# A change to a kernel

A Trainium2 kernel in raw Bass. Each change is traced through the code before it is run; then its result is given, and at the end why.

## The inputs

From the reference program:

~~~python
D_MODEL = 1024
BATCH = 1
SEQ = 256
DEPTH = 2
PLE_DIM = 256
ROPE_THETA = 10000.0
EPS = 1e-6
NEG_INF = -1e30
HEAD_DIM = 64
A_HEADS = 8
A_KV_GROUPS = 2
A_CMP_LEN = 32
A_CMP_STRIDE = 16
A_CMP_HIDDEN = 256
A_SEL_LEN = 64
A_TOPK = 16
A_WINDOW = 512
A_Q_CHUNK = 128
A_FORCE_BONUS = 1e4
B_HEADS = 8
B_KV_HEADS = 2
B_WINDOW = 128
B_BLOCK = 128
C_HEADS = 8
C_Q_RANK = 256
C_KV_RANK = 256
C_NOPE = 64
C_ROPE = 32
C_V = 64
C_Q_BLOCK = 128
D_FF = int(math.ceil(8 * D_MODEL / 3 / 256)) * 256
A_Q = A_HEADS * HEAD_DIM
A_KV = A_KV_GROUPS * HEAD_DIM
A_GATES = A_HEADS * 3
B_Q = B_HEADS * HEAD_DIM
B_KV = B_KV_HEADS * HEAD_DIM
IN_SIZES = (A_Q, A_KV, A_KV, A_KV, A_KV, A_KV, A_KV, A_GATES, B_Q, B_KV, B_KV, C_Q_RANK, C_KV_RANK, C_ROPE)
IN_COLS = sum(IN_SIZES)
A_OUT = A_HEADS * HEAD_DIM
B_OUT = B_HEADS * HEAD_DIM
C_OUT = C_HEADS * C_V
MEM_LEN = 256
CONV_WIDTH = 4
SSD_D_INNER = D_MODEL
SSD_HEAD_DIM = 64
SSD_HEADS = SSD_D_INNER // SSD_HEAD_DIM
SSD_GROUPS = 2
def setup_inputs(seed=0):
    out = dict(first_inputs(seed))
    for name, value in second_inputs(seed + 1).items():
        if name != "x":
            out[name + "_2"] = value
    return out
def setup_inputs(seed=0):
    import zlib
    import numpy as np
    out = dict(_drawn_inputs(seed))
    spreads = {}
    factors = {'a_cmp_pos_k': 5.27,
     'b_sinks': 5.005,
     'c_q_norm': 5.286,
     'c_kv_norm': 3.265,
     'ple_norm': 3.438,
     'norm_xattn_2': 8.0,
     'norm_mem_2': 8.0,
     'norm_ffn_2': 7.651,
     'norm_final_2': 8.698,
     'ssd_conv_b_2': 3.256,
     'ssd_norm_2': 4.419,
     'ml_conv_b_2': 4.407,
     'ml_i_bias_2': 64.0,
     'ml_norm_2': 7.428,
     'hgrn_lb_logits_2': 8.0,
     'hgrn_norm_2': 6.205}
    for name, (base, spread) in spreads.items():
        noise = np.random.default_rng([zlib.crc32(name.encode()), seed]).standard_normal(out[name].shape)
        drawn = base * np.exp(spread * noise) if base else spread * noise
        out[name] = __import__('jax').numpy.asarray(drawn.astype(out[name].dtype))
    for name, factor in factors.items():
        out[name] = (out[name] * factor).astype(out[name].dtype)
    return out
~~~

## The kernel

This version passes the check below. Parts that the changes do not touch are left out, as marked.

~~~python
from contextlib import ExitStack, contextmanager
import numpy as np
import concourse.bass as bass
from concourse import mybir
F32 = mybir.dt.float32
F32R = mybir.dt.float32r
I32 = mybir.dt.int32
U32 = mybir.dt.uint32
ALU = mybir.AluOpType
ACT = mybir.ActivationFunctionType
AX = mybir.AxisListType.X
P = 128
D = 1024
KT = D // P
T = 256
# ... lines 16 to 19 left out
HD = 64
BLK = 512
CHUNK_BLOCKS = 4
CHUNK = BLK * CHUNK_BLOCKS
ARENA = 28600
SLOTS = 8
BATCHES = 20
N_CMP = (T - 32) // 16 + 1
# ... lines 28 to 43 left out
    at, out = 0, {}
# ... lines 45 to 74 left out
        self.eng, self.sem, self.n = eng, sem, 0
# ... lines 76 to 83 left out
class Linear:
    def __init__(self, k, n, chunk0, group0):
        self.k, self.n, self.chunk0, self.group0 = k, n, chunk0, group0
    def chunk_ends(self, block):
        return block % CHUNK_BLOCKS == CHUNK_BLOCKS - 1 or block == self.k * self.n - 1
class Split:
    HIGH_SLOTS = 3
    def __init__(self, k, ph, start, without=0, quarters=False, ready={}):
        self.k, self.ph, self.quarters = k, ph, quarters
        self.first, self.last = ph.first_chunk + len(ready), k.next_chunk - without
# ... lines 94 to 98 left out
    def chunk_high(self, act, v):
        k, c = self.k, v - self.first
        k.wait_chunk(act, v)
        if c >= self.HIGH_SLOTS and v not in self.home:
            old = v - self.HIGH_SLOTS
            act.wait_ge(k.ring_free[old % SLOTS], k.uses_before(old) + 1)
        act.activation(self.high_of(v), k.ring[:, v % SLOTS, :], ACT.Copy).then_inc(self.ph.sem("chunk_high"), 1)
    def chunk_low(self, dve, v):
        k, c = self.k, v - self.first
        dve.wait_ge(self.ph.sem("chunk_high"), c + 1)
        whole = k.ring[:, v % SLOTS, :]
# ... lines 110 to 119 left out
    def quarter(self, i):
        return slice(i * BLK, (i + 1) * BLK)
    def quarters_high(self, act, quarters):
        for i in quarters:
            if i == 0:
                self.k.wait_chunk(act, self.first)
            whole = self.k.ring[:, self.first % SLOTS, :]
# ... lines 127 to 129 left out
    def quarters_low(self, dve, quarters):
        for i in quarters:
# ... lines 132 to 136 left out
            dve.tensor_tensor(self.k.ring_low[slot][:, cols], self.k.ring[:, slot, cols], self.high[:, 0, cols].bitcast(F32), ALU.subtract
# ... lines 138 to 153 left out
    def upto(self, part, lin, n, ahead):
        end = min(lin.chunk0 + -(-(n + 1) * lin.k // CHUNK_BLOCKS) + ahead, self.last)
        begin, self.done[part] = self.done[part], max(end, self.done[part])
        return range(begin, end)
    def parts(self, v, block):
        cols = slice(block % CHUNK_BLOCKS * BLK, (block % CHUNK_BLOCKS + 1) * BLK)
# ... lines 160 to 176 left out
    def sem(self, what):
        if what not in self.sems:
            self.sems[what] = self.kern.nc.alloc_semaphore(name=f"{self.name}_{what}_{self.kern.n_phases}")
        return self.sems[what]
# ... lines 181 to 198 left out
class Kernel:
    def __init__(self, nc, dram, stack):
# ... lines 201 to 205 left out
        def sb(name, shape, dt=F32):
            return stack.enter_context(nc.sbuf_tensor(name, shape, dt))
# ... lines 208 to 210 left out
        self.ring, ring_offset = sb_placed("ring", [P, SLOTS, CHUNK])
# ... lines 212 to 215 left out
        self.ident = sb("ident", [P, P])
# ... lines 217 to 234 left out
        self.ring_free = [stack.enter_context(nc.semaphore(f"ring_free{s}")) for s in range(SLOTS)]
# ... lines 236 to 288 left out
    def load_ahead(self, sp, ph, first=None, end=None):
        end = self.next_chunk if end is None else end
        for v in range(ph.first_chunk if first is None else first, end):
# ... lines 292 to 304 left out
            sp.wait_ge(self.ring_free[s], uses)
            sp.dma_start(self.ring[:, s, :], self.dram["stream"][source]
                         ).then_inc(self.ring_full[s], 16)
        if self.layer is not None and end == CHUNKS_1:
            for a in range(max(CHUNKS_1 + SLOTS, VIRTUAL_1), VIRTUAL_1 + SLOTS):
                s = a % SLOTS
                sp.wait_ge(self.ring_free[s], (self.layer + 1) * USES_1[s])
                sp.dma_start(self.ring[:, s, :], self.dram["stream"][(self.layer + 1) * CHUNKS_1 + (a - VIRTUAL_1)]
                             ).then_inc(self.ring_full[s], 16)
    def linear_tok(self, pe, ph, lin, xT, widths=None, split=None, turned=None, between={}):
        for n in range(lin.n):
            self.linear_group(pe, ph, lin, xT, False, widths, split, n, turned, between)
    def linear_T(self, pe, ph, lin, xT, split=None, turned=None, between={}):
        for n in range(lin.n):
            self.linear_group(pe, ph, lin, xT, True, None, split, n, turned, between)
    def linear_group(self, pe, ph, lin, xT, feature_major, widths, split, n, turned=None, between={}):
# ... lines 321 to 324 left out
        for k in range(lin.k):
# ... lines 326 to 330 left out
            v = lin.chunk0 + block // CHUNK_BLOCKS
# ... lines 332 to 335 left out
            else:
                if block % CHUNK_BLOCKS == 0:
                    self.wait_chunk(pe, v)
                passes = [(xT, self.ring[:, v % SLOTS, (block % CHUNK_BLOCKS) * BLK:(block % CHUNK_BLOCKS + 1) * BLK])]
            if feature_major:
                for f in range(4):
                    for i, (x, w) in enumerate(passes):
                        last = pe.matmul(self.ps[:, 2 * pair + f // 2, (f % 2) * T:(f % 2 + 1) * T],
                                         w[:, f * P:(f + 1) * P], x[:, k, :], start=(k == 0 and i == 0 and f % 2 == 0),
                                         stop=(k == lin.k - 1 and i == len(passes) - 1 and f % 2 == 1),
                                         skip_group_check=True)
# ... lines 347 to 352 left out
            if lin.chunk_ends(block) and k < lin.k - 1:
                last.then_inc(self.ring_free[v % SLOTS], 1)
        last.then_inc(ph.sem("pair_done"), 1)
    def linear_piece(self, pe, ph, lin, x, n, ks, fs, turned, done, toks=slice(0, T), frees=None, first=None, after=0):
# ... lines 357 to 362 left out
        for k in ks:
# ... lines 364 to 366 left out
            v = lin.chunk0 + block // CHUNK_BLOCKS
            self.wait_chunk(pe, v)
            w = self.ring[:, v % SLOTS, block % CHUNK_BLOCKS * BLK:(block % CHUNK_BLOCKS + 1) * BLK]
            for f in fs:
                last = pe.matmul(self.ps[:, 2 * pair + f // 2, (f % 2) * T + toks.start:(f % 2) * T + toks.stop], w[:, f * P:(f + 1) * P],
                                 x[:, k, toks], start=(k == 0 and f % 2 == 0), stop=(k == lin.k - 1 and f % 2 == 1), skip_group_check=True)
            if frees and lin.chunk_ends(block) and k < lin.k - 1:
                last.then_inc(self.ring_free[v % SLOTS], 1)
        if ks[-1] == lin.k - 1 and done:
            last.then_inc(ph.sem(done), 1)
    def take(self, eng, ph, lin, n, release=True):
# ... lines 378 to 380 left out
        if release and lin.chunk_ends(block):
            eng.sem_inc(self.ring_free[(lin.chunk0 + block // CHUNK_BLOCKS) % SLOTS], 1)
        pair = g % 2
        return self.ps[:, 2 * pair:2 * pair + 2, :], ph.sem(f"pair_free{pair}")
    def keep_busy(self, pe, bank, count):
        for _ in range(count):
            pe.matmul(self.ps[:, bank, 0:2 * P], self.ident[:], self.causal[:], start=True, stop=True)
    def transposes(self, pe, ph, name, groups, banks):
        for i, group in enumerate(groups):
            if i >= len(banks):
                pe.wait_ge(ph.sem(f"{name}_copied"), i - len(banks) + 1)
            for src, col in group:
                p, f = src.shape[0], int(np.prod(src.shape[1:]))
                last = pe.transpose(self.ps[0:f, banks[i % len(banks)], col:col + p], src, self.ident[0:p, 0:p])
# ... lines 395 to 400 left out
    def rstd_vector_before(self, dve, ph, link, ss, ms, width, tag=""):
        ins = dve.tensor_scalar(ms, ss, 1.0 / width, EPS, ALU.mult, ALU.add)
        ins.then_inc(ph.sem("mean_ready" + tag), 1)
    def rstd_scalar(self, act, ph, link, ms, y, tag="", turn=1):
        act.wait_ge(ph.sem("mean_ready" + tag), turn)
        act.activation(y, ms, ACT.Sqrt).then_inc(ph.sem("rough_ready" + tag), 1)
    def rstd_vector_after(self, dve, ph, link, ms, y, t, tag="", turn=1):
# ... lines 408 to 413 left out
class Turned:
    def __init__(self, ph, sources, parts, diag=None, tag="mix_"):
# ... lines 416 to 421 left out
    def turn(self, pe):
# ... lines 423 to 426 left out
        for j in range(self.groups):
            if j >= 4:
                pe.wait_ge(self.split_ready, 2 * (j - 4) + 2)
            for i in (2 * j, 2 * j + 1):
                tile, f = self.sources[i // KT][0], i % KT
                for m in range(MT):
                    out, x = self.bank(i)[:, m * P:(m + 1) * P], tile[:, m, f * P:(f + 1) * P]
                    if self.diag is None:
                        last = pe.transpose(out, x, self.kern.ident[:])
# ... lines 436 to 449 left out
class Norm(Turned):
    def __init__(self, ph, x, gain, parts, diag, junk=None, tag="norm_", stat=0):
        super().__init__(ph, [(x, gain)], parts, diag[:, 0:MT * P].rearrange("p (m t) -> p m t", m=MT), tag)
        self.ph, self.x, self.tag = ph, x, tag
# ... lines 454 to 460 left out
    def statistics(self, dve, link):
# ... lines 462 to 465 left out
        for m in range(MT):
            dve.tensor_scalar(self.diag[:, m, :], self.kern.ident[:], self.y[:, m:m + 1], None, ALU.mult).then_inc(self.diag_ready, 1)
class LateNorm:
    HALF = KT // 2
    def __init__(self, ph, x, gain, parts, junk, tag, stat=0):
        self.ph, self.kern, self.x, self.gain, self.high, self.low, self.junk, self.tag = ph, ph.kern, x, gain, parts[0], parts[1], junk, tag
# ... lines 472 to 478 left out
    def turn(self, pe, half):
        pe.wait_ge(self.x_added, half + 1)
        for i in self.tiles(half):
            for m in range(MT):
                last = pe.transpose(self.bank(i)[:, m * P:(m + 1) * P], self.x[:, m, i * P:(i + 1) * P], self.kern.ident[:])
# ... lines 484 to 508 left out
class TileNorm:
    HALF = KT // 2
    def __init__(self, ph, x, gain, whole, junk, tag, stat):
        self.ph, self.kern, self.x, self.gain, self.whole, self.junk, self.tag = ph, ph.kern, x, gain, whole, junk, tag
# ... lines 513 to 517 left out
        at = (i % 2) * T + m * P
# ... lines 519 to 521 left out
    def turn(self, pe, m, half):
        pe.wait_ge(self.x_added, 2 * m + half + 1)
        for i in self.tiles(half):
            last = pe.transpose(self.bank(i, m), self.x[:, m, i * P:(i + 1) * P], self.kern.ident[:])
# ... lines 526 to 531 left out
    def half_squares(self, act, half):
        act.wait_ge(self.x_added, half + 1)
        cols = slice(half * BLK, (half + 1) * BLK)
# ... lines 535 to 552 left out
    def finish(self, dve, link, m):
        one = slice(m, m + 1)
# ... lines 555 to 575 left out
def constants_phase(k):
    with k.phase("constants") as ph:
# ... lines 578 to 587 left out
        with k.engines(ph) as block:
            @block.sync
            def _(sp):
# ... lines 591 to 594 left out
                for s in range(SLOTS):
                    sp.dma_start(k.ring[:, s, :], k.dram["stream"][s]).then_inc(k.ring_full[s], 16)
# ... lines 597 to 599 left out
            def _(pool):
                link = Chain(pool, ph.sem("pool_chain"))
                for tile, value in ((k.ident, 0.0), (k.ones, 1.0), (k.causal, 0.0), (k.band, 0.0),
# ... lines 603 to 610 left out
                select(k.ident[:], ALU.not_equal, 1.0, 0, [[-1, P]], 1)
# ... lines 612 to 660 left out
class Tiles1:
    def __init__(self, k):
# ... lines 663 to 687 left out
        self.win, _ = k.at(ARENA - 32 * 4 * N_CMP, 32, 4 * N_CMP)
# ... lines 689 to 696 left out
        self.hid, self.hid2 = self.kvcT[:, 0, :], self.kvcT[:, 1, :]
# ... lines 698 to 702 left out
        self.hidT, b = k.in_hT(b, 2, 4, N_CMP)
# ... lines 704 to 712 left out
def project_phase(k, z):
    with k.phase("project") as ph:
# ... lines 715 to 723 left out
        n4 = 4 * N_CMP
# ... lines 725 to 727 left out
        with k.engines(ph) as block:
            @block.sync
            def _(sp):
                k.load_ahead(sp, ph, end=gates.chunk0)
                if k.layer == 0:
                    sp.dma_start(k.gain_row[:], k.dram["gain_rows"][0]).then_inc(ph.sem("gain_loaded"), 16)
                k.load_ahead(sp, ph, gates.chunk0)
# ... lines 735 to 737 left out
            def _(pe):
# ... lines 739 to 752 left out
                def turn_heads(first, count):
                    def turn(pe):
                        pe.wait_ge(ph.sem("rotated"), 3)
                        for i in range(first, first + count):
                            if i >= 2:
                                pe.wait_ge(ph.sem("heads_copied"), i - 1)
                            for src, col in jobs[i]:
                                last = pe.transpose(k.ps[:, 6 + i % 2, col:col + P], src, k.ident[:])
# ... lines 761 to 770 left out
            def _(pool):
                pool.memset(z.win[0:HD, :, 2 * N_CMP:n4], 0.0).then_inc(ph.sem("windows_padded"), 1)
                pool.memset(z.win[HD:P, :, 0:2 * N_CMP], 0.0).then_inc(ph.sem("windows_padded"), 1)
            @block.vector
            def _(dve):
# ... lines 776 to 818 left out
                for g in range(2):
                    steps = z.kvcT[:, g, :].rearrange("p (n s) -> p s n", s=16)
                    for a in range(2):
                        for kv in range(2):
                            rows, at = slice(HD * kv, HD * kv + HD), (2 * kv + g) * N_CMP
                            dve.tensor_tensor(z.win[rows, 16 * a:16 * a + 16, at:at + N_CMP], steps[rows, :, a:a + N_CMP],
                                              bc(pos[rows, 16 * a:16 * a + 16].unsqueeze(2), [HD, 16, N_CMP]), ALU.add)
# ... lines 826 to 858 left out
    def __init__(self, q, key, value, n_keys, scale, out, mask, coef=None, sink=None, add=False):
        self.q, self.key, self.value, self.n_keys, self.scale, self.out = q, key, value, n_keys, scale, out
        self.mask, self.coef, self.sink, self.add = mask, coef, sink, add
        self.key_tiles = [(i, min(P, n_keys - i)) for i in range(0, n_keys, P)]
    def per_group(self, ap):
        return ap.rearrange("p (g h) -> p g h", g=2)
BOUND = 1.0e38
def mixed_attention_phase(k, z, batches):
    nb = len(batches)
    probs, probsT, sums, nmax = z.probs, z.probsT, z.sum, z.nmax
    with k.phase("attention") as ph:
        w1, qup, kvup = ph.linear("cmp_w1", grouped=False), ph.linear("q_up"), ph.linear("kv_up")
# ... lines 871 to 877 stand in the diff
        branch_low_at = k.ring_low[branch % SLOTS]
        halves = [slice(CHUNK // 2, CHUNK), slice(0, CHUNK // 2)]
        def scores_ps(b):
            return k.ps[:, 2 * (b % 2):2 * (b % 2) + 2, :].rearrange("p a (h n) -> p (a h) n", h=2)
        def out_ps(b):
            return k.ps[:, 6, 0:T]
        def up_bank(i):
            return shared if i < 5 else spare
        def turn_bank(i):
            return shared if i in (4, 6) else spare
        def turn_of(i):
            return (z.qC, z.qcT, z.kC, z.kcT)[i % 4 // 2 * 2:][:2] + ((0, 2, 0, 2, 1, 3, 1, 3)[i],)
        with k.engines(ph) as block:
            @block.sync
            def _(sp):
                k.load_ahead(sp, ph)
# ... lines 894 to 899 stand in the diff
                pool.wait_ge(ph.sem("up_copied"), 3)
                x1, x2 = z.qC[:, :, :, HD:HD + 16], z.qC[:, :, :, HD + 16:96]
                shape = [P, MT, 8, 16]
                c, s = bc(cos.unsqueeze(2), shape), bc(sin.unsqueeze(2), shape)
                link.note(pool.tensor_tensor(z.t3, x1, s, ALU.mult))
                link(pool.tensor_tensor(z.t4, x2, s, ALU.mult))
                link.note(pool.tensor_tensor(x1, x1, c, ALU.mult))
                link(pool.tensor_tensor(x2, x2, c, ALU.mult))
                link.note(pool.tensor_tensor(x1, x1, z.t4, ALU.subtract))
                link(pool.tensor_tensor(x2, x2, z.t3, ALU.add))
                pool.sem_inc(ph.sem("queries_rotated"), 1)
                pool.wait_ge(ph.sem("hidden_done"), 1)
                pool.tensor_copy(z.kC[:, :, :, HD:96], bc(z.kpr.unsqueeze(2), [P, MT, 8, 32])).then_inc(ph.sem("keys_roped"), 1)
            @block.tensor
            def _(pe):
# ... lines 915 to 927 left out
                def turn(b):
# ... lines 929 to 934 left out
                    for i, (k0, n) in enumerate(bt.key_tiles):
                        for h in range(4):
                            last = pe.transpose(k.ps[0:n, 4 + i, h * P:(h + 1) * P], probs[:, b % 3, h, k0:k0 + n], k.ident[:])
# ... lines 938 to 941 left out
                    if b >= 1:
                        pe.wait_ge(ph.sem("out_copied"), b)
                    for pair in ((0, 2), (1, 3)):
                        for i in range(len(bt.key_tiles)):
                            for h in pair:
                                v, n = bt.value(h, i), bt.key_tiles[i][1]
                                base, at = HD * (h // 2), h % 2
                                last = pe.matmul(out_ps(b)[base:base + HD, at * P:(at + 1) * P], v, probsT[0:n, b % 2, i, h, :],
                                                 start=(i == 0), stop=(i == len(bt.key_tiles) - 1))
                    last.then_inc(ph.sem("out_ready"), 1)
                def hidden(first, count):
                    for step in range(first, first + count):
# ... lines 954 to 961 stand in the diff
                        last.then_inc(ph.sem("hidden_done"), 1)
                def query_up(i):
                    if i == 0:
                        k.wait_chunk(pe, qup.chunk0)
                    if i >= 1:
                        pe.wait_ge(ph.sem("up_copied"), i)
                    w = k.ring[:, qup.chunk0 % SLOTS, :]
                    if i < 2:
                        for j in range(2):
                            last = pe.matmul(up_bank(i), z.cT[:, j, i * P:(i + 1) * P], w[:, j * BLK:(j + 1) * BLK], start=(j == 0), stop=(j == 1))
                    else:
                        for m in range(MT):
                            for j in range(2):
                                last = pe.matmul(up_bank(i)[:, m * T:(m + 1) * T], z.cT[:, j, m * P:(m + 1) * P],
                                                 w[:, (2 + j) * BLK:(2 + j) * BLK + T], start=(j == 0), stop=(j == 1))
                    last.then_inc(ph.sem("up_done"), 1)
                def key_up(i):
                    n, m = divmod(i - 3, 2)
                    if i == 3:
                        k.wait_chunk(pe, kvup.chunk0)
# ... lines 982 to 988 stand in the diff
                    for j in range(2):
                        last = pe.matmul(up_bank(i), z.cT[:, 2 + j, m * P:(m + 1) * P], w[:, (2 * n + j) * BLK:(2 * n + j + 1) * BLK],
# ... lines 991 to 1004 stand in the diff
                    for g in range(2):
                        for j in range(2):
                            last = pe.matmul(spare[0:N_CMP, P + g * HD:P + (g + 1) * HD], z.hidT[:, j, 2 + g, :], w2v[:, j, :],
                                             start=(j == 0), stop=(j == 1))
                    last.then_inc(ph.sem("compressed_done"), 1)
                def turn_heads(i):
                    if i == 0:
                        pe.wait_ge(ph.sem("queries_rotated"), 1)
                        pe.wait_ge(ph.sem("up_copied"), 7)
                        pe.wait_ge(ph.sem("keys_roped"), 1)
                    elif i < 4:
                        pe.wait_ge(ph.sem("c_copied"), i)
# ... lines 1017 to 1019 left out
                    for a in range(2):
                        for m in range(MT):
                            last = pe.transpose(turn_bank(i)[0:96, a * T + m * P:a * T + (m + 1) * P], src[:, m, 2 * j + a, :], k.ident[:])
                    last.then_inc(ph.sem("c_turned"), 1)
                scores(0)
                scores(1)
                hidden(0, 8)
                for b in range(nb):
                    if b + 2 < nb:
                        scores(b + 2)
                    if 1 <= b <= 3:
                        query_up(b - 1)
                    if 4 <= b <= 5:
                        key_up(b - 1)
                    if 12 <= b <= 13:
                        turn_heads(2 * b - 21)
                    turn(b)
                    if b >= 1:
# ... lines 1038 to 1048 stand in the diff
                    if 9 <= b <= 11:
                        turn_heads(b - 9)
                    if 12 <= b <= 13:
                        turn_heads(2 * b - 20)
                    if b == 14:
                        turn_heads(7)
                values(nb - 1)
            @block.vector
            def _(dve):
                link = Chain(dve, ph.sem("dve_chain"))
                def mask(b):
                    bt = batches[b]
                    dve.wait_ge(ph.sem("scores_ready"), b + 1)
# ... lines 1062 to 1094 left out
                    if bt.coef is not None:
                        link(dve.tensor_tensor(bt.per_group(s), bt.per_group(s), bt.coef, ALU.mult))
                    p = probs[:, b % 3, :, 0:bt.n_keys]
                    dve.tensor_tensor(p, p, bc(s.unsqueeze(2), [P, 4, bt.n_keys]), ALU.mult).then_inc(ph.sem("probs_scaled"), 1)
                def out(b):
                    bt = batches[b]
                    dve.wait_ge(ph.sem("out_ready"), b + 1)
                    o = out_ps(b).rearrange("p (h n) -> p h n", h=2)
                    if bt.add:
                        dve.wait_ge(ph.sem("out_copied"), b)
                        ins = dve.tensor_tensor(bt.out, o, bt.out, ALU.add)
                    else:
                        ins = dve.tensor_copy(bt.out, o)
# ... lines 1108 to 1116 stand in the diff
                def hidden_gelu():
                    dve.wait_ge(ph.sem("hidden_exp"), 1)
# ... lines 1119 to 1127 stand in the diff
                    dve.tensor_copy(z.vcmp[0:N_CMP], spare[0:N_CMP, P:2 * P].rearrange("p (a b) -> p a b", a=2)
                                    ).then_inc(ph.sem("compressed_copied"), 1)
                def take_heads(i):
                    dve.wait_ge(ph.sem("c_turned"), i + 1)
                    _, dst, j = turn_of(i)
                    dve.tensor_copy(dst[0:96, 2 * j:2 * j + 2, :].rearrange("p a t -> p (a t)"), turn_bank(i)[0:96, :]
                                    ).then_inc(ph.sem("c_copied"), 1)
                def heads_low(i, turn):
                    dve.wait_ge(ph.sem("heads_high"), turn)
                    dve.tensor_tensor(z.oT_low[:, i], z.oT[:, i], z.heads_high[:, i].bitcast(F32), ALU.subtract
                                      ).then_inc(ph.sem("heads_split"), 1)
                def branch_low(i):
                    dve.wait_ge(ph.sem("branch_high"), i + 1)
# ... lines 1141 to 1146 stand in the diff
                    scale(b)
                    if b >= 2:
                        out(b - 2)
                    if 17 <= b <= 18:
                        branch_low(b - 17)
                    if b == 19:
                        heads_low(1, 1)
                    if b + 2 < nb:
                        mask(b + 2)
                    if b == 3:
                        take_hidden()
                    if b == 4:
# ... lines 1159 to 1166 stand in the diff
                        take_heads(2 * b - 21)
                        take_heads(2 * b - 20)
                    if b == 14:
                        take_heads(7)
                out(nb - 2)
                heads_low(0, 2)
                out(nb - 1)
            @block.scalar
            def _(act):
                link = Chain(act, ph.sem("act_chain"))
                def exps(b):
                    bt = batches[b]
# ... lines 1179 to 1195 left out
                def take_query(i):
# ... lines 1197 to 1199 left out
                    else:
                        act.sem_inc(k.ring_free[qup.chunk0 % SLOTS], 1)
                        act.activation(flat_qC[:, :, BLK:768], up_bank(i).rearrange("p (m d) -> p m d", m=MT), ACT.Copy
                                       ).then_inc(ph.sem("up_copied"), 1)
                def take_key(i):
# ... lines 1205 to 1208 left out
                    if i == 6:
                        act.sem_inc(k.ring_free[kvup.chunk0 % SLOTS], 1)
# ... lines 1211 to 1222 left out
                def branch_high(i):
                    if i == 0:
                        k.wait_chunk(act, branch)
                    act.activation(z.branch_high[:, halves[i]], k.ring[:, branch % SLOTS, halves[i]], ACT.Copy
# ... lines 1227 to 1229 left out
                for b in range(nb):
# ... lines 1231 to 1236 left out
                    if b == 5:
                        act.wait_ge(ph.sem("cubes_ready"), 1)
                        act.activation(hid2, hid2, ACT.Exp, scale=-1.5957691216057308).then_inc(ph.sem("hidden_exp"), 1)
# ... lines 1240 to 1256 left out
def back_phase(k, z):
    with k.phase("back") as ph:
# ... lines 1259 to 1282 left out
        with k.engines(ph) as block:
            @block.sync
            def _(sp):
                k.load_ahead(sp, ph, end=ffn_in.chunk0)
# ... lines 1287 to 1290 left out
                k.load_ahead(sp, ph, ffn_in.chunk0, gate.chunk0)
# ... lines 1292 to 1294 left out
                k.load_ahead(sp, ph, gate.chunk0)
# ... lines 1296 to 1324 left out
            def _(act):
                def merged_high(n):
                    act.wait_ge(ph.sem("merged_ready"), n + 1)
                    cols = slice(half * n, half * n + half)
                    act.activation(z.merged_high[:, cols, :], z.mergedT[:, cols, :], ACT.Copy).then_inc(ph.sem("merged_high"), 1)
                def round_hidden(n):
                    act.wait_ge(ph.sem("hidden_ready"), n + 1)
# ... lines 1332 to 1372 left out
            def _(dve):
                link = Chain(dve, ph.sem("dve_chain"))
                def merged_low(n):
                    dve.wait_ge(ph.sem("merged_high"), n + 1)
                    cols = slice(half * n, half * n + half)
# ... lines 1378 to 1418 left out
                for m in range(MT):
                    dve.tensor_scalar(diag[:, m, :], k.ident[:], norm.y[:, m:m + 1], None, ALU.mult).then_inc(ph.sem("diag_ready"), 1)
# ... lines 1421 to 1423 left out
                for n in range(ffn_in.n):
# ... lines 1425 to 1436 left out
                    dve.tensor_tensor(up, up, silu[:, n % 2], ALU.mult).then_inc(ph.sem("hidden_ready"), 1)
# ... lines 1438 to 1457 left out
def first_layer(k):
# ... lines 1459 to 1463 left out
    group = lambda h: slice(HD * (h // 2), HD * (h // 2) + HD)
    def batch(kind, pair, m):
        toks = slice(m * P, (m + 1) * P)
# ... lines 1467 to 1471 left out
        both = lambda ap: ap.rearrange("p (g h) -> p g h", g=2)[:, :, 2 * pair:2 * pair + 2]
# ... lines 1473 to 1522 left out
def even_mixer_phase(k, z):
    with k.phase("even_mixer") as ph:
# ... lines 1525 to 1544 left out
        with k.engines(ph) as block:
# ... lines 1546 to 1549 left out
            def _(pe):
                def rows(s):
# ... lines 1552 to 1567 left out
                def turn_x(i):
                    def turn(pe):
                        if i >= 2:
                            pe.wait_ge(ph.sem("x_copied"), i - 1)
                        for src, col in jobs[i]:
                            last = pe.transpose(k.ps[:, 6 + i % 2, col:col + P], src, k.ident[:])
# ... lines 1574 to 1589 left out
                rows(0)
                k.linear_group(pe, ph, lx, parts, True, None, split, 2)
                rows(1)
# ... lines 1593 to 1608 left out
                rows(2)
                k.linear_group(pe, ph, lz, parts, False, None, split, 0)
                own(1)
                rows(3)
# ... lines 1613 to 1714 left out
            def _(dve):
# ... lines 1716 to 1726 left out
                def mask(s):
# ... lines 1728 to 1731 left out
                    rows = flat(6).rearrange("p (h l) -> p h l", l=P)
                    dve.tensor_tensor(z.decay[:, g], rows, bc(k.upper_add[:].unsqueeze(1), [P, 8, P]), ALU.add
# ... lines 1734 to 1817 left out
def mlstm_phase(k, z):
    with k.phase("mlstm") as ph:
        H, DH = 4, 256
# ... lines 1821 to 1832 left out
        it, logf, bcum, r, mt, at_, emt, rb = (st(i).rearrange("p (m h) -> p m h", m=MT) for i in range(8))
# ... lines 1834 to 1837 left out
        w = lambda lin: k.ring[:, lin.chunk0 % SLOTS, :].rearrange("p (h a e) -> p h a e", h=H, a=2)
        xc = z.xcT[:, XBC_T:20, :]
        with k.engines(ph) as block:
# ... lines 1841 to 1891 left out
            def _(dve):
# ... lines 1893 to 1907 left out
                rows = [k.ps[:, 4 + c, :].rearrange("p (h s) -> p h s", h=H) for c in range(MT)]
                link(dve.tensor_reduce(rmax[:, 0:H], rows[0], AX, ALU.max))
# ... lines 1910 to 1914 left out
                for c in range(MT):
                    link(dve.tensor_tensor(g[:, H * c:H * c + H, :], rows[c], bc(k.causal[:, P:2 * P].unsqueeze(1), [P, H, P]), ALU.add))
# ... lines 1917 to 1969 left out
                for i in range(2 * H):
                    c, h = divmod(i, H)
                    cols = slice(h * DH, (h + 1) * DH)
# ... lines 1973 to 1976 left out
            def _(pe):
                for i in range(4):
                    lin = lq if i < 2 else lk
                    if i % 2 == 0:
                        k.wait_chunk(pe, lin.chunk0)
# ... lines 1982 to 1994 left out
                pe.sem_inc(k.ring_free[lq.chunk0 % SLOTS], 1)
                k.wait_chunk(pe, lv.chunk0)
# ... lines 1997 to 2003 left out
                for c in range(MT):
                    for h in range(H):
                        last = pe.matmul(k.ps[:, 4 + c, h * P:(h + 1) * P], bc(r[:, c, h:h + 1], [P, P]), k.ident[:], start=True, stop=True)
                last.then_inc(ph.sem("rows_done"), 1)
                pe.wait_ge(ph.sem("v_copied"), 2)
                pe.sem_inc(k.ring_free[lv.chunk0 % SLOTS], 1)
# ... lines 2010 to 2014 left out
                def scores(i):
                    c, h = divmod(i, H)
                    toks = slice(c * P, (c + 1) * P)
# ... lines 2018 to 2046 left out
                for i in range(2 * H):
                    pe.wait_ge(ph.sem("mixed"), i + 1)
                    pe.transpose(k.ps[:, 4 + i % 2, 0:P], qk[:, i % 2], k.ident[:]).then_inc(ph.sem("qk_turned"), 1)
# ... lines 2050 to 2053 left out
                    if i == 0:
                        pe.wait_ge(ph.sem("kw_ready"), 1)
                        pe.sem_inc(k.ring_free[lk.chunk0 % SLOTS], 1)
# ... lines 2057 to 2069 left out
def mixer_out(k, ph, split, lin, sources, gains, memory, mem_norm):
# ... lines 2071 to 2073 left out
    def sync(sp):
        sp.dma_start(memory, k.dram["mem"]).then_inc(ph.sem("mem_loaded"), 16)
        k.load_ahead(sp, ph, end=lin.chunk0 + chunks_of(lin.k, lin.n))
    def tensor(pe):
        mix.turn(pe)
        k.linear_tok(pe, ph, lin, (mix_high, mix_low), split=split, turned=mix, between={(1, 2): mem_norm.turn})
# ... lines 2080 to 2125 left out
def odd_mixer_phase(k, z):
    with k.phase("odd_mixer") as ph:
# ... lines 2128 to 2145 left out
        with k.engines(ph) as block:
# ... lines 2147 to 2150 left out
            def _(pe):
                def att(m):
                    toks = slice(m * P, (m + 1) * P)
# ... lines 2154 to 2177 left out
                for c in range(3):
                    rows, m = slice(HD * (c % 2), HD * (c % 2) + HD), c // 2
                    if c > 0:
                        pe.wait_ge(ph.sem("gate_ready"), c)
                    for h in range(8):
                        last = pe.matmul(flat(LOCAL[c])[:, h * P:(h + 1) * P], z.kd[rows, m, h, :], z.v[rows, m, h * P:(h + 1) * P],
# ... lines 2184 to 2186 left out
                for c in range(1, 4):
                    pe.wait_ge(ph.sem("state_ready"), c)
                    out = slice(HD * (c % 2), HD * (c % 2) + HD)
# ... lines 2190 to 2273 left out
            def _(dve):
# ... lines 2275 to 2293 left out
                def carry(c):
                    dve.wait_ge(ph.sem("carried_done"), c)
                    rows = slice(HD * (c % 2), HD * (c % 2) + HD)
                    o = z.y[rows, c // 2, :]
                    link(dve.tensor_tensor(o, flat(CARRIED[c - 1])[rows, :], o, ALU.add))
# ... lines 2299 to 2369 left out
def cross_attention(k, ph, split, lins, expert_lin, memory, mem_norm, mem_parts, late_start, expert_loads, expert_early):
# ... lines 2371 to 2379 left out
    spare, _ = k.at(a, 2, D)
# ... lines 2381 to 2387 left out
    split.home[lo.chunk0 + 3], _ = k.at_parts(SCORES_FROM + 16 * PE_KEYS, CHUNK)
# ... lines 2389 to 2391 left out
    norm = Norm(ph, k.x, k.p2("norm_xattn"), (x_high, k.hT_low), diag, junk=(spare[:, 0, :], spare[:, 1, :]), tag="x_", stat=8)
    def sync(sp):
        k.load_ahead(sp, ph, lk.chunk0, lo.chunk0)
        expert_loads(sp)
        k.load_ahead(sp, ph, lo.chunk0, expert_lin.chunk0)
    def tensor(pe):
# ... lines 2398 to 2403 left out
        def turn(m):
            pe.wait_ge(ph.sem("probs_scaled"), m + 1)
            for i in range(2):
                for h in range(4):
                    last = pe.transpose(k.ps[:, bank(m) + i, h * P:(h + 1) * P], probs[:, m, h, i * P:(i + 1) * P], k.ident[:])
# ... lines 2409 to 2420 left out
        def outputs(m):
            pe.wait_ge(ph.sem("out_split"), m + 1)
            toks = slice(m * P, (m + 1) * P)
            for n in range(2):
# ... lines 2425 to 2427 left out
                for kt in range(KT):
# ... lines 2429 to 2431 left out
                    chunk = lo.chunk0 + block_at // CHUNK_BLOCKS
# ... lines 2433 to 2437 left out
                    if m == 1 and lo.chunk_ends(block_at) and kt < KT - 1:
                        last.then_inc(k.ring_free[chunk % SLOTS], 1)
                last.then_inc(ph.sem("first_tile_out" if m == 0 else "pair_done"), 1)
        k.linear_T(pe, ph, lk, (mem_high, mem_low), split, turned=mem_norm, between={(1, 0): norm.turn})
# ... lines 2442 to 2445 left out
        k.linear_T(pe, ph, lq, (x_high, k.hT_low), split, turned=norm)
        k.linear_group(pe, ph, lv, (mem_high, mem_low), False, None, split, 0, between={(0, 1): both_scores})
# ... lines 2448 to 2455 left out
        link = Chain(act, ph.sem("xa_act_chain"))
# ... lines 2457 to 2495 left out
    def vector(dve, link):
# ... lines 2497 to 2515 left out
        for m in range(MT):
            dve.wait_ge(ph.sem("out_high"), m + 1)
            toks = slice(m * P, (m + 1) * P)
# ... lines 2519 to 2522 left out
class Peer:
    def __init__(self, k):
# ... lines 2525 to 2547 left out
        self.rows, a = k.at(a, 4, 2 * D)
# ... lines 2549 to 2552 left out
        for values, to, at in jobs:
            link.note(dve.max(to[:, 0:8], values))
        link.sync()
        for values, to, at in jobs:
            link.note(dve.max_index(at[:, 0:8], to[:, 0:8], values))
        link.sync()
    def top16(self, dve, link, jobs, have=0):
        if have == 0:
            self.top8(dve, link, jobs)
        for values, to, at in jobs:
            link.note(dve.match_replace(values, to[:, 0:8], values, -3e38))
        link.sync()
        for values, to, at in jobs:
            link.note(dve.max(to[:, 8:16], values))
        link.sync()
        for values, to, at in jobs:
# ... lines 2569 to 2573 left out
    def keys(self, dve, link, u, which, have=0):
        self.top16(dve, link, self.key_jobs(u, which), have)
    def first_eight(self, dve, ph, link, staged):
        E = PE_TOP // 2
        own = slice(PE_TOP, PE_TOP + E)
# ... lines 2579 to 2585 left out
        at = self.raw2[:, 1, 0:E]
# ... lines 2587 to 2600 left out
        link(dve.scalar_tensor_tensor(out=self.index[:, 0:E], in0=self.part[:, 0, own], scalar=float(PE_KEYS),
                                      in1=self.part[:, 1, own], op0=ALU.mult, op1=ALU.add))
# ... lines 2603 to 2630 left out
    def place(self, dve, ph, link, u, n, staged):
        had = PE_TOP // 2 if u == 0 else 0
        slots = slice(UNIT_FROM[u] + had, UNIT_FROM[u + 1])
        link(dve.scalar_tensor_tensor(out=self.index[:, slots], in0=self.part[:, 0, had:n * PE_TOP], scalar=float(PE_KEYS),
                                      in1=self.part[:, 1, had:n * PE_TOP], op0=ALU.mult, op1=ALU.add))
        dve.tensor_copy(staged[:, slots], self.index[:, slots]).then_inc(ph.sem("routed"), 1)
    def share(self, dve, ph, link, u, n):
        slots = slice(UNIT_FROM[u], UNIT_FROM[u + 1])
# ... lines 2639 to 2682 left out
def experts(k, ph, lq, lo, z, norm, layer):
# ... lines 2684 to 2687 left out
    first = lq.chunk0
# ... lines 2689 to 2691 left out
    rows = [z.rows[:, r, :] for r in range(4)] + [k.ring[:, slot[c], :] for c in range(8)]
    late, _ = k.at(z.late_start, 4, 2 * D)
    rows += [late[:, r, :] for r in range(4)]
# ... lines 2695 to 2700 left out
    def sync(sp):
# ... lines 2702 to 2713 left out
        for c in range(8):
# ... lines 2715 to 2721 left out
            sp.wait_ge(k.ring_free[slot[c]], k.uses_before(a))
            sp.dma_start(k.ring[:, slot[c], :], k.dram["stream"][DEPTH * CHUNKS_1 + a]
# ... lines 2724 to 2729 left out
    def pool(pool):
# ... lines 2731 to 2734 left out
        for g in range(GROUPS):
# ... lines 2736 to 2747 left out
            elif 2 <= pair < 6:
                for c in (2 * pair - 4, 2 * pair - 3):
                    pool.wait_ge(k.ring_free[slot[c]], k.uses_before(first + c) + 1)
# ... lines 2751 to 2753 left out
            for s in range(g * PER_GROUP, (g + 1) * PER_GROUP):
                pool.indirect_dma_start(rows[row_of[s]], None, table, bass.IndirectOffsetOnAxis(ap=staged[:, s:s + 1], axis=0)
                                        ).then_inc(k.gathered[row_of[s]], 16)
    def vector(dve, link):
# ... lines 2758 to 2780 left out
        z.keys(dve, link, 0, (0, 1), have=8)
# ... lines 2782 to 2793 left out
        def dot(g, which=0):
            for s in range(g * PER_GROUP, (g + 1) * PER_GROUP) if which == 0 else [g * PER_GROUP + which - 1]:
                row, r = row_of[s], s % ROWS
                dve.wait_ge(k.gathered[row], 16 * (layer * row_of.count(row) + use_of[s] + 1))
                dve.tensor_tensor_reduce(rows[row][:, 0:D], rows[row][:, 0:D], z.xt[:, s // SLOTS_PER_TOKEN, :], 1.0, 0.0,
                                         ALU.mult, ALU.add, dots[:, r:r + 1]).then_inc(ph.sem("dots_done"), 1)
        def weigh(g):
# ... lines 2801 to 2810 left out
            for s in mine:
# ... lines 2812 to 2815 left out
                dve.scalar_tensor_tensor(out=x, in0=rows[row_of[s]][:, D:2 * D], scalar=z.weights[:, s % ROWS:s % ROWS + 1], in1=x,
# ... lines 2817 to 2859 left out
    def scalar(act):
        link = Chain(act, ph.sem("act_chain"))
# ... lines 2862 to 2898 left out
        def diagonals(g):
# ... lines 2900 to 2902 left out
            for s in range(g * PER_GROUP, (g + 1) * PER_GROUP):
# ... lines 2904 to 2906 left out
                act.activation(diag[:, r, :], k.ident[:], ACT.Copy, scale=z.weights[:, r:r + 1]).then_inc(ph.sem("diag_ready"), 1)
# ... lines 2908 to 2957 left out
    first_tile, second_tile = slice(0, P), slice(P, T)
# ... lines 2959 to 2967 left out
        k.linear_piece(pe, ph, lq, k.hT, 0, range(0, 4), range(0, 2), norm, None, toks=first_tile, first=False)
# ... lines 2969 to 2975 left out
    def tensor(pe):
# ... lines 2977 to 2987 left out
        def add_rows(g):
# ... lines 2989 to 2991 left out
            for s in range(g * PER_GROUP, (g + 1) * PER_GROUP):
                if s % 4 == 3:
                    continue
                for n in range(2):
                    last = pe.matmul(k.ps[:, bank + n, :], diag[:, s % ROWS, :], rows[row_of[s]][:, D + n * BLK:D + (n + 1) * BLK],
# ... lines 2997 to 3017 left out
def attend_phase(k, layer, name, sources, gains):
    z = Peer(k)
    with k.phase(name) as ph:
# ... lines 3021 to 3024 left out
        at = 2 * KT * T
        memory, at = k.at(at, MT, D)
        spare, _ = k.at(at, 2, 2 * D)
        mem_high, at = k.at_parts(at, KT, T)
        mem_low, at = k.at_parts(at, KT, T)
        mem_diag, _ = k.at(NORM_ROWS + MT * P, MT * P)
        mem_norm = Norm(ph, memory, k.p2("norm_mem"), (mem_high, mem_low), mem_diag,
                        junk=(spare[:, 0, 0:D], spare[:, 1, 0:D]), tag="mem_", stat=32)
# ... lines 3033 to 3102 left out
def layer_chunks(i, a):
# ... lines 3104 to 3108 left out
    both = np.stack([gate.reshape(D, FF_T // 2, 256), up.reshape(D, FF_T // 2, 256)], axis=2).reshape(D, -1)
    w1 = np.concatenate([a["a_cmp_w1_k"][i].reshape(32, HD, 256).transpose(1, 0, 2),
                         a["a_cmp_w1_v"][i].reshape(32, HD, 256).transpose(1, 0, 2)])
    w1 = w1.reshape(P, 4, CHUNK).transpose(1, 0, 2)
    pair_rows = lambda w: paired(w.T).T
    parts = [chunked(paired(cut["q"])), chunked(cat("ks", "kw", "bk", "kc")), chunked(paired(cut["bq"])),
             chunked(cat("vc", "vs", "vw", "bv")), chunked(cat("cq", "ckv")), chunked(a["w_branch_gate"][i]), w1,
# ... lines 3116 to 3120 left out
    two = lambda w: rows_of(w).reshape(P, -1)
# ... lines 3122 to 3179 left out
~~~

## The check

Each version is built for the chip and then run in the instruction-level simulator with its race detector on. The run must end, and the outputs must be finite and agree with the reference within bounds. A version can fail by a data race, a semaphore race, a deadlock, NaN or inf, wrong values, a read of memory that it has not written, or a refusal by the build. The simulator fills memory that was never written with NaN and refuses most reads of bytes that still belong to an earlier tile.

## Change 1, to the kernel above

~~~diff
--- before.py
+++ after.py
@@ -871,7 +871,9 @@
         cos, sin = k.rope[:, 0, :, 32:48], k.rope[:, 1, :, 32:48]
         w2k, w2v = k.p1("w2k", 2), k.p1("w2v", 2)
         n4 = 4 * N_CMP
-        hid, hid2 = z.hid[0:n4], z.hid2[0:n4]
+        hid, hid2 = z.hidT.rearrange("p j a n -> p (j a n)"), z.hid2[:, 0:2 * n4]
+        step_rows = [slice(0, n4), slice(HD, HD + n4)]
+        both_steps = z.hid2[:, P:P + n4]
         flat_qC = z.qC.rearrange("p m h d -> p m (h d)")
         spare, shared = k.ps[:, 7, :], k.ps[:, 5, :]
         branch = k.next_chunk
@@ -894,6 +896,7 @@
             @block.gpsimd
             def _(pool):
                 link = Chain(pool, ph.sem("pool_chain"))
+                pool.memset(z.hid[HD // 2:HD], 0.0).then_inc(ph.sem("hidden_padded"), 1)
                 kpe = z.small[:, :, 0:32].unsqueeze(2)
                 rotate(pool, link, kpe, z.kpr.unsqueeze(2), cos, sin, z.t3[:, :, 0:1], z.t4[:, :, 0:1]).then_inc(ph.sem("kpe_rotated"), 1)
                 pool.wait_ge(ph.sem("kpe_rotated"), 1)
@@ -954,8 +957,8 @@
                         v = w1.chunk0 + step // 8
                         if step % 8 == 0:
                             k.wait_chunk(pe, v)
-                        last = pe.matmul(spare[0:n4, 0:T], z.win[:, step, :], k.ring[:, v % SLOTS, (step % 8) * T:(step % 8 + 1) * T],
-                                         start=(step == 0), stop=(step == 31))
+                        last = pe.matmul(spare[step_rows[step % 2], 0:T], z.win[:, step, :], k.ring[:, v % SLOTS, (step % 8) * T:(step % 8 + 1) * T],
+                                         start=(step < 2), stop=(step >= 30))
                         if step % 8 == 7 and step < 31:
                             last.then_inc(k.ring_free[v % SLOTS], 1)
                     if step == 31:
@@ -982,7 +985,7 @@
                     if i < 5:
                         pe.wait_ge(ph.sem("up_copied"), i)
                     if i == 5:
-                        pe.wait_ge(ph.sem("hidden_copied"), 1)
+                        pe.wait_ge(ph.sem("hidden_taken"), 1)
                     if i == 6:
                         pe.wait_ge(ph.sem("compressed_copied"), 1)
                     w = k.ring[:, kvup.chunk0 % SLOTS, :]
@@ -991,14 +994,15 @@
                                          start=(j == 0), stop=(j == 1))
                     last.then_inc(ph.sem("up_done"), 1)
                 def turn_hidden():
+                    pe.wait_ge(ph.sem("hidden_copied"), 2)
+                    pe.sem_inc(k.ring_free[(w1.chunk0 + 3) % SLOTS], 1)
+                    for j in range(2):
+                        last = pe.matmul(spare[:, j * n4:(j + 1) * n4], z.hid[0:HD + n4, j * P:(j + 1) * P], both_steps[0:HD + n4],
+                                         start=(j == 0), stop=(j == 1), skip_group_check=True)
+                    last.then_inc(ph.sem("hidden_turned"), 1)
+                def compress():
                     pe.wait_ge(ph.sem("up_copied"), 6)
                     pe.wait_ge(ph.sem("hidden_gelu"), 1)
-                    pe.sem_inc(k.ring_free[(w1.chunk0 + 3) % SLOTS], 1)
-                    for j in range(2):
-                        last = pe.transpose(spare[:, j * n4:(j + 1) * n4], hid[:, j * P:(j + 1) * P], k.ident[0:n4, 0:n4])
-                    last.then_inc(ph.sem("hidden_turned"), 1)
-                def compress():
-                    pe.wait_ge(ph.sem("hidden_ready"), 1)
                     for g in range(2):
                         for j in range(2):
                             pe.matmul(spare[HD * g:HD * g + HD, 0:N_CMP], w2k[:, j, :], z.hidT[:, j, g, :], start=(j == 0), stop=(j == 1))
@@ -1038,11 +1042,11 @@
                         values(b - 1)
                     if b <= 3:
                         hidden(8 + 6 * b, 6)
+                    if b == 4:
+                        turn_hidden()
                     if b == 5:
                         key_up(5)
                     if b == 6:
-                        turn_hidden()
-                    if b == 7:
                         compress()
                     if b == 8:
                         key_up(6)
@@ -1108,9 +1112,13 @@
                     ins.then_inc(ph.sem("out_copied"), 1)
                 def take_hidden():
                     dve.wait_ge(ph.sem("hidden_done"), 1)
-                    dve.tensor_copy(hid, spare[0:n4, 0:T]).then_inc(ph.sem("hidden_copied"), 1)
+                    dve.wait_ge(ph.sem("hidden_padded"), 1)
+                    for rows in step_rows:
+                        dve.tensor_copy(z.hid[rows], spare[rows, 0:T]).then_inc(ph.sem("hidden_copied"), 1)
                 def hidden_cubes():
-                    dve.wait_ge(ph.sem("hidden_copied"), 1)
+                    dve.wait_ge(ph.sem("hidden_turned"), 1)
+                    dve.tensor_copy(hid, spare[:, 0:2 * n4]).then_inc(ph.sem("hidden_taken"), 1)
+                    dve.wait_ge(ph.sem("hidden_taken"), 1)
                     link(dve.tensor_tensor(hid2, hid, hid, ALU.mult))
                     link(dve.tensor_scalar(hid2, hid2, 0.044715, 1.0, ALU.mult, ALU.add))
                     dve.tensor_tensor(hid2, hid2, hid, ALU.mult).then_inc(ph.sem("cubes_ready"), 1)
@@ -1119,9 +1127,6 @@
                     link(dve.tensor_scalar(hid2, hid2, BOUND, 1.0, ALU.min, ALU.add))
                     link(dve.reciprocal(hid2, hid2))
                     dve.tensor_tensor(hid, hid, hid2, ALU.mult).then_inc(ph.sem("hidden_gelu"), 1)
-                def hidden_across():
-                    dve.wait_ge(ph.sem("hidden_turned"), 1)
-                    dve.tensor_copy(z.hidT.rearrange("p j a n -> p (j a n)"), spare[:, 0:2 * n4]).then_inc(ph.sem("hidden_ready"), 1)
                 def take_compressed():
                     dve.wait_ge(ph.sem("compressed_done"), 1)
                     link(dve.tensor_copy(z.kcmpT, spare[:, 0:N_CMP]))
@@ -1141,6 +1146,7 @@
                     cols = halves[i]
                     dve.tensor_tensor(branch_low_at[:, cols], k.ring[:, branch % SLOTS, cols], z.branch_high[:, cols].bitcast(F32),
                                       ALU.subtract).then_inc(ph.sem("branch_split"), 1)
+                link(dve.tensor_tensor(both_steps, k.ident[:, 0:n4], k.ident[:, HD:HD + n4], ALU.add))
                 mask(0)
                 mask(1)
                 for b in range(nb):
@@ -1159,8 +1165,6 @@
                         hidden_cubes()
                     if b == 5:
                         hidden_gelu()
-                    if b == 6:
-                        hidden_across()
                     if b == 7:
                         take_compressed()
                     if 12 <= b <= 13:
~~~

### Trace

1. Hunks, with n4 = 4·15 = 60, T = 256, HD = 64.
- H1: `hid` becomes the flat view of `z.hidT`, [128,120]. `hid2` = `z.hid2[:, 0:120]`. `step_rows` = 0:60 and 64:124. `both_steps` = `z.hid2[:, 128:188]`.
- H2: Pool memset of `z.hid[32:64]`, new semaphore `hidden_padded`.
- H3: the `hidden` matmuls alternate between two partition ranges of bank 7, start at steps 0 and 1, stop at 30 and 31.
- H4: `key_up(5)` waits `hidden_taken` instead of `hidden_copied`.
- H5: `turn_hidden` waits `hidden_copied` ≥ 2, frees the ring slot, and runs two matmuls into bank 7. `compress` takes over the waits `up_copied` 6 and `hidden_gelu` 1.
- H6: `turn_hidden` moves to b = 4, `compress` to b = 6.
- H7: `take_hidden` makes two copies. `hidden_cubes` copies PSUM into `hidT`.
- H8: `hidden_across` and `hidden_ready` are removed.
- H9: VectorE builds `both_steps` from `ident`.
- H10: the call of `hidden_across` is removed.

2. H3, accumulation. Step 0 writes partitions 0..59 (quadrants 0 and 1) with start. Step 1 writes 64..123 (quadrants 2 and 3) with start. Step 16 adds into 0:60, step 31 into 64:124. Does step 1's start clear step 0's bits? The Trainium skill, "PSUM — Partial Sum Buffer", limits the clear to the quadrants written and calls groups in different quadrants of one bank independent, so both sums survive. Both groups are column tiles with the same row tile, K = 128, and start partitions 0 and 64 are legal tile positions. The passing `values` loop also interleaves groups on partitions 0:64 and 64:128 of bank 6 for heads (0, 2). Each group is closed by its own stop, at 30 and at 31.

3. Completion of both groups. `hidden_done` rides on step 31. The same PSUM page says matmuls complete in program order, so step 30 has finished as well, and `take_hidden` may read both ranges.

4. Who writes `z.hid[0:124]` before `turn_hidden` reads it? Rows 0:60 and 64:124 come from the two VectorE copies, rows 60:64 from the memset of 32:64. The memset and the first copy overlap in rows 32:60, and `dve.wait_ge(ph.sem("hidden_padded"), 1)` puts the copy after the memset. PE waits `hidden_copied` ≥ 2, which both copies must reach, so the padding is ordered through VectorE. The memset overwrites `kvcT[:, 0, :]`, last read in the project phase when `z.win` is built. The phase boundary code is left out; the compressed batches read `kcmpT` and `vcmp` in the printed lines, not `kvcT`. The memset targets SBUF and starts at partition 32, which GpSimd may do.

5. H9, `both_steps`. Element [p, c] = ident[p, c] + ident[p, 64+c]: one at p = c and at p = 64+c, zero for rows 60..63. Both inputs start at partition 0. Columns 128:188 of `z.hid2` do not meet the `hid2` columns 0:120. It is the first VectorE instruction of the phase and is linked. PE reads it after `hidden_copied` ≥ 2, which VectorE raises later in its stream, after the link's wait. `Chain` is left out; its uses elsewhere (write then dependent read) show it as a completion wait.

6. H5, values. out[f, c] = Σp hid[p, j·128+f] · both_steps[p, c] = even sum + odd sum, transposed. The zero rows of `both_steps` meet zeros, not NaN. Shapes: lhsT [124,128], rhs [124,60], out [128,60]. j = 0 starts and clears the bits of the whole bank on all four quadrants, writing columns 0:60. j = 1 has no start, finds columns 60:120 clear, and overwrites. The layout (j a n) equals the old transposed one. GELU is elementwise, so applying it after the transpose gives the same numbers. The sum is now split in two fp32 halves, a rounding-size change.

7. Bank 7 hand-offs in PE order.
- `hidden` → VectorE copies (`hidden_done`).
- `turn_hidden` at b = 4 waits `hidden_copied` 2, so the reads are finished.
- VectorE copy to `hidT` waits `hidden_turned`.
- `key_up(5)` uses `up_bank(5)` = spare and waits `hidden_taken` 1.
- `compress` waits `up_copied` 6, the ScalarE read of key 5.
- `key_up(6)` waits `compressed_copied`.
Every writer of the bank follows the last reader through a semaphore. `key_up(3)` and `key_up(4)` use bank 5.

8. Removed wait `hidden_ready`. `compress` reads `z.hidT`, now last written by `tensor_tensor(hid, hid, hid2)`, which raises `hidden_gelu`, the semaphore `compress` waits on. In `hidden_cubes` the copy is followed by a wait on `hidden_taken` before the read of `hid`. The ScalarE exp on `hid2` [128,120] waits `cubes_ready`, and `hidden_gelu` waits `hidden_exp`. All 128 partitions of `hid2` are written by the first multiply. Could `hidT` be fp32r or alias live data? `in_hT` is left out. `compress` feeds `hidT` to matmuls with `w2k`, as before. It is now written at VectorE b = 4 instead of b = 6, within the same phase.

9. The ring release. `ring_free` of w1's fourth chunk is now raised at PE b = 4 after `hidden_copied` ≥ 2, which follows `hidden_done` and hence the end of step 31. The count is still one increment, only earlier.

10. Deadlock, b = 3 to 7.
- PE b = 3 ends with steps 26..31. VectorE b = 3 runs scale(3), out(1), mask(5), take_hidden. scores(5) is issued at the start of PE b = 3.
- PE b = 4: scores(6), key_up(3), turn(4) needs scale(4), which follows take_hidden on VectorE. That needs only PE b = 3 and the Pool memset, Pool's first instruction.
- PE b = 4 continues with values(3), which needs `out_copied` 3, out(2) at VectorE b = 4 before mask(6). Then `turn_hidden` proceeds.
- VectorE b = 4 `hidden_cubes` waits `hidden_turned`, which needs nothing later on VectorE. turn(4) also needs ScalarE work whose lines are left out; key_up(3) needs `up_copied` 3 as before.
- PE b = 5 `key_up(5)` waits `hidden_taken`, given at VectorE b = 4.
- PE b = 6: `compress` sits where `turn_hidden` sat with the identical two waits, `up_copied` 6 and `hidden_gelu` 1, so they can be met there.
- `take_compressed` at VectorE b = 7 finds `compressed_done` raised earlier than before.
One new coupling: scale(5) on VectorE now follows PE's `turn_hidden`, which precedes turn(5) on PE, so no cycle forms.

11. Semaphore counts. `hidden_copied` is raised twice and waited only at 2. `hidden_taken`, `hidden_padded` and `hidden_turned` are raised once and waited at 1. No intermediate value is waited on.

12. Weighing. No fault follows from the printed lines. The riskiest new access is the PE read of `z.hid[0:124]`, written by Pool and VectorE. It is closed by `dve.wait_ge(ph.sem("hidden_padded"), 1)` together with `pe.wait_ge(ph.sem("hidden_copied"), 2)`. The residual doubts are the two interleaved groups in bank 7 without `skip_group_check`, and the unseen placement of `hidT`. The forecast is a pass.

Verdict before the run: it passes the check (chance of passing: 80 in 100).

### Result

The version failed with a data race.

~~~text
RaceCondition: Serialization hazard (Pool instruction with Q7 core 0 writing SBUF partitions 32-47 then Pool instruction with Q7 core 2 writing SBUF partitions 32-47): the earlier instruction is Pool instruction #28 and engine Pool is only synchronized with Pool instructions through #27 when the current instruction issues; two Q7 cores both reading, or both writing, the same 16 SBUF partitions at the same time can corrupt data and hang the Pool engine (seen on trn2 hardware). Make the Pool engine wait for the earlier instruction's completion before it issues the current one.
Earlier instruction:
I-1537 :  PL Memset out=[dt.float32@arena_set+924160:[[28600, 32], [1, 256]]] mode=Const constant=0  update:S[attention_hidden_padded_2]++1
Current instruction:
I-1538 :  PL TensorTensor out=[dt.float32@hT_set+1024:[[2048, 128], [128, 2], [1, 16]]] in=[dt.float32@arena_set+11520:[[28600, 128], [56, 2], [1, 16]], dt.float32@rope_set+128:[[192, 128], [48, 2], [1, 16]]] op=AluOpType.mult  update:S[attention_pool_chain_2]++1
~~~

## Trying a fix

The message names Pool instruction #28, the memset of `z.hid[HD // 2:HD]`, and the TensorTensor I-1538 after it. In a Pool instruction the Q7 cores are counted from the operand's start partition, so core 0 serves partitions 32-47 of the memset. I-1538, the first printed operation of `rotate`, writes 128 partitions from 0, so core 2 serves 32-47. Pool has waited only through #27, so both cores may write there at once, although the bytes differ. The added memset line set this off: `hidden_padded` is awaited by VectorE alone. A repair must make Pool itself await the memset's completion before `rotate`. A wait directly after the memset also covers every later Pool instruction. The other printed Pool operations of this phase start at partition 0, so the slip has no second printed place here.

~~~diff
--- before.py
+++ after.py
@@ -898,4 +898,5 @@
                 link = Chain(pool, ph.sem("pool_chain"))
                 pool.memset(z.hid[HD // 2:HD], 0.0).then_inc(ph.sem("hidden_padded"), 1)
+                pool.wait_ge(ph.sem("hidden_padded"), 1)
                 kpe = z.small[:, :, 0:32].unsqueeze(2)
                 rotate(pool, link, kpe, z.kpr.unsqueeze(2), cos, sin, z.t3[:, :, 0:1], z.t4[:, :, 0:1]).then_inc(ph.sem("kpe_rotated"), 1)
~~~

Pool now issues I-1538 only after the memset has finished, so cores 0 and 2 never serve partitions 32-47 together. The memset waits for nothing in this phase, so no cycle arises. The count stays at one increment, and VectorE's wait at 1 still holds. The remaining risk is a fault that the race stopped the run from reaching: the interleaved groups in bank 7, or the earlier write of `hidT`, whose placement is left out. A pass is likely. Chance of passing: 87 in 100.

The patched version passed the check.

The pass confirms that Pool's own wait removes the reported race and that no later fault stops the check; the patched version was not run on a chip. The patch cures the fault and gives up only the overlap of the memset with Pool's next instruction. A memset of all of `z.hid` from partition 0 is another, untested, mend, so the sentence that a repair "must make Pool itself await the memset's completion" is too strong. Calling I-1538 "the first printed operation of `rotate`" is wrong: the body of `rotate` is not printed, so the match with `rotate` is inferred from the order of the Pool lines and from the `pool_chain` semaphore in the message.

## Why change 1 failed

The deciding rule comes from the message: two Q7 cores must not both read, or both write, the same 16 partitions at once, even at different bytes; here both write. The Trainium skill, "GPSIMD Engine Reference", agrees that consecutive Pool instructions are no barrier between cores.

In the original kernel `rotate` opened Pool's stream in this phase, with no offset write before it. The message reports corruption and hangs on trn2 (not run here).

The trace in hindsight. Step 4 stopped too early, at a sentence that is true, since the patched version keeps this start: "The memset targets SBUF and starts at partition 32, which GpSimd may do." It checked legality and the order towards VectorE and PE, and assumed that Pool's own stream needed nothing. No step visited the memset's neighbour on Pool, though the diff prints `rotate(pool, link, ...)` shortly after it, with the memset not passed through `link`. The question to ask was which Q7 core serves partitions 32-63 in each.

Step 12's "No fault follows from the printed lines" is therefore false, and it ranked the wrong access as riskiest. Step 4 also says the compressed batches read `kcmpT` and `vcmp` "in the printed lines"; only their writes are printed. The trace named no fault at all.

To carry over. When a change adds a GpSimd instruction that starts at a partition other than its neighbours' start, check the Pool instructions before and after it. If both read, or both write, some of the same partitions, even in different tensors, and different Q7 cores serve them, look for what orders Pool behind the earlier one's completion, for instance a wait by Pool itself on its completion semaphore.
